# A change to a kernel

A Trainium2 kernel in raw Bass. Each change is traced through the code before it is run; then its result is given, and at the end why.

## The inputs

From the reference program:

~~~python
D_MODEL = 1024
BATCH = 1
SEQ = 256
DEPTH = 2
HEAD_DIM = 64
N_HEADS = D_MODEL // HEAD_DIM
SB_HEADS = N_HEADS // 4
DIL_HEADS = N_HEADS - SB_HEADS
DIL_PATTERNS = ((128, 1), (512, 4), (2048, 16))
DIL_GROUP_HEADS = DIL_HEADS // len(DIL_PATTERNS)
OUT_WIDTH = (SB_HEADS + DIL_GROUP_HEADS) * HEAD_DIM
BLOCK = 128
N_BUCKETS = 32
MAX_DISTANCE = 2048
D_FF = 2816
RWKV_HEAD = 64
RWKV_HEADS = D_MODEL // RWKV_HEAD
D_DECAY_LORA = 64
D_AAA_LORA = 64
D_GATE_LORA = 160
NORM_EPS = 1e-6
GN_EPS = 64e-5
NEG_INF = -1e30
N_EVEN = (DEPTH + 1) // 2
N_ODD = DEPTH // 2
D_PLE = 256
D_POOL = 512
D_CONV = D_MODEL - D_POOL
POOL_WINDOWS = (2, 4, 8, 16)
N_POOL_GROUPS = len(POOL_WINDOWS)
POOL_GROUP_DIM = D_POOL // N_POOL_GROUPS
CONV_WIDTH = 31
D_IN_PROJ = D_POOL + 2 * D_CONV
D_FF_DENSE = 2816
N_EXPERTS = 8
TOP_K = 2
D_FF_EXPERT = 3584
N_DENSE = (DEPTH + 1) // 2
N_MOE = DEPTH // 2
DEEPNORM_ALPHA = (2.0 * DEPTH) ** 0.25
DEEPNORM_BETA = (8.0 * DEPTH) ** -0.25
def setup_inputs(seed=0):
    out = dict(first_inputs(seed))
    for name, value in second_inputs(seed + 1).items():
        if name != "x":
            out[name + "_2"] = value
    return out
def setup_inputs(seed=0):
    import zlib
    import numpy as np
    out = dict(_drawn_inputs(seed))
    spreads = {}
    factors = {'attn_q_norm': 7.901,
     'attn_k_norm': 7.716,
     'rw_w1': 8.0,
     'rw_w2': 8.0,
     'rw_a2': 2.903,
     'rw_kk': 80.579,
     'rw_lnx_b': 8.0,
     'pool_scale_2': 23.347,
     'conv_b_2': 6.582,
     'conv_ln_g_2': 27.573,
     'conv_ln_b_2': 29.994}
    for name, (base, spread) in spreads.items():
        noise = np.random.default_rng([zlib.crc32(name.encode()), seed]).standard_normal(out[name].shape)
        drawn = base * np.exp(spread * noise) if base else spread * noise
        out[name] = __import__('jax').numpy.asarray(drawn.astype(out[name].dtype))
    for name, factor in factors.items():
        out[name] = (out[name] * factor).astype(out[name].dtype)
    return out
~~~

## The kernel

This version passes the check below. Parts that the changes do not touch are left out, as marked.

~~~python
from contextlib import ExitStack
import numpy as np
import concourse.bass as bass
from concourse import mybir
F32 = mybir.dt.float32
F32R = mybir.dt.float32r
ALU = mybir.AluOpType
ACT = mybir.ActivationFunctionType
AX_X = mybir.AxisListType.X
P = 128
D = 1024
T = 256
KT = D // P
TT = T // P
# ... lines 15 to 19 left out
HEAD = 64
SB_HEADS = 4
DIL_HEADS = 12
DIL_PATTERNS = ((128, 1), (512, 4), (2048, 16))
N_GROUPS = len(DIL_PATTERNS)
GROUP_HEADS = DIL_HEADS // N_GROUPS
# ... lines 26 to 28 left out
SCALE = HEAD ** -0.5
# ... lines 30 to 41 left out
HALVES = 4
# ... lines 43 to 66 left out
N_LOGIT = P + 2 * P
def constant_arrays():
    row, col = np.arange(P)[:, None], np.arange(P)[None, :]
    c = np.zeros((P, N_CONST), np.float32)
    def put(name, value):
        at = CONST_AT[name]
# ... lines 73 to 84 left out
    before = (row < col).astype(np.float32)
    stick = np.concatenate([before, np.ones((P, P), np.float32), before], axis=1)
# ... lines 87 to 154 left out
    def step(self, name):
        self.count += 1
        if self.counted:
            assert self.value[name] == self.count, (name, self.value[name], self.count)
        else:
            assert name not in self.value, name
            self.value[name] = self.count
        return self.semaphore, 1
    def at(self, name):
        return self.semaphore, self.value[name] if self.counted else 1
# ... lines 165 to 196 left out
        source, scratch = sb_rounded("source", 2 * KT * T)
        self.source = source[:, 0:KT * T], source[:, KT * T:2 * KT * T]
# ... lines 199 to 202 left out
        self.x, self.xn, self.sq = sb("x_T", KT * T), sb("normed_T", KT * T), sb("squares", KT * T)
# ... lines 204 to 206 left out
        self.std, self.rstd, self.mean = sb("std", T), sb("rstd", T), sb("mean", T)
        self.crowded = sb("crowded", 1, mybir.dt.int32)
        self.bank = [ctx.enter_context(nc.psum_tensor(f"bank{i}", [P, 512], F32)) for i in range(8)]
# ... lines 210 to 212 left out
        self.w_hi_ready, self.w_ready, self.w_read = sem("weights_hi_ready"), sem("weights_ready"), sem("weights_taken")
# ... lines 214 to 216 left out
        self.tables_landed, self.rw_masks_landed = sem("attn_tables_landed"), sem("rwkv_masks_landed")
# ... lines 218 to 220 left out
        self.src_hi, self.src = track("source_hi_ready"), track("source_ready")
        self.all_src_hi, self.all_src = track("all_source_hi_ready"), track("all_source_ready")
        self.x_added, self.x_normed = track("x_added"), track("x_normed")
        self.norm_sums, self.norm_roots, self.normed = track("norm_sums"), track("norm_roots"), track("normed")
        self.ffn, self.all = FfnTracks(track, "ffn"), FfnTracks(track, "all")
        self.at_mm, self.at_act = track("attn_products_done"), track("attn_scalar_done")
        self.at_dve, self.at_pool = track("attn_vector_done"), track("attn_gpsimd_done")
# ... lines 228 to 237 left out
        self.square_sum = track("squares_added")
# ... lines 239 to 247 left out
        self.unit = {(name, i): n for n, (name, i, _) in enumerate(stream)}
        self.halves = [(n, s) for n, (_, _, split) in enumerate(stream) if split for s in range(2)]
        self.half = {(*stream[n][:2], s): j for j, (n, s) in enumerate(self.halves)}
# ... lines 251 to 257 left out
        self.slot, self.landing, self.before = [], [], []
# ... lines 259 to 266 left out
        one = Uncounted()
# ... lines 268 to 274 left out
    def col(self, name, i=0):
        return self.param[:, PARAM_AT[name] + i:PARAM_AT[name] + i + 1]
    def con(self, name):
        at = CONST_AT[name]
        return self.const[:, at:at + dict(CONSTS)[name]]
    def landed(self, n):
        return self.slot_landed[self.slot[n]], self.landing[n]
    def raw_unit(self, name, i, rows=P, cols=UNIT):
        return self.raw_slots[self.slot[self.unit[name, i]]][0:rows, 0:cols]
    def weights(self, j):
        at = slice((j % HALVES) * HALF, (j % HALVES + 1) * HALF)
        return self.w_hi[:, at], self.w_lo[:, at]
    def taken(self, name, i, part=1):
        return self.w_read, self.half[name, i, part] + 1
def blk(tile, k, w=T):
    return tile[:, k * w:(k + 1) * w]
# ... lines 291 to 293 left out
def ahead(k, name, i, part, done, most=HALVES):
    n = k.unit[name, i]
    if part is None:
        before = [j for j, (m, _) in enumerate(k.halves) if m < n]
# ... lines 298 to 303 left out
def split_hi(k, name, i, part=None, most=HALVES):
    for j in ahead(k, name, i, part, k.hi_done, most):
        if j == 0:
            k.act.wait_ge(k.first_landed, 16)
        elif j == 1 or k.halves[j][1] == 0:
            k.act.wait_ge(*k.landed(k.halves[j][0]))
        if j >= HALVES:
            k.act.wait_ge(k.w_read, j - HALVES + 1)
        k.act.copy(k.weights(j)[0], raw_half(k, j)).then_inc(k.w_hi_ready, 1)
        k.hi_done = j + 1
def split_lo(k, name, i, part=None, most=HALVES):
    for j in ahead(k, name, i, part, k.lo_done, most):
        hi, lo = k.weights(j)
        k.dve.wait_ge(k.w_hi_ready, j + 1)
        k.dve.tensor_tensor(lo, raw_half(k, j), hi.bitcast(F32), ALU.subtract).then_inc(k.w_ready, 1)
        k.lo_done = j + 1
def split_both(split, k, name, i):
    split(k, name, i, 0)
    split(k, name, i, 1)
def mm(k, dst, lhsT, rhs, start, stop, shared=False):
    return k.pe.matmul(dst, lhsT, rhs, start=start, stop=stop, skip_group_check=shared)
def mm3(k, dst, w, at, src, src_at, start, stop, shared, moving_weights=False):
    for i, (a, b) in enumerate(((0, 0), (0, 1), (1, 0))):
        lhsT, rhs = (src[b][:, src_at], w[a][:, at]) if moving_weights else (w[a][:, at], src[b][:, src_at])
        ins = mm(k, dst, lhsT, rhs, start and i == 0, stop and i == 2, shared)
    return ins
def source_hi(k, fill, i, piece, width=T, src_hi=None):
    src_hi = src_hi or k.src_hi
    k.act.copy(blk(k.source[0], i, width), piece).then_inc(*src_hi.step((fill, i)))
def source_lo(k, fill, i, piece, width=T, src_hi=None, src=None):
    src_hi, src = src_hi or k.src_hi, src or k.src
    k.dve.wait_ge(*src_hi.at((fill, i)))
    k.dve.tensor_tensor(blk(k.source[1], i, width), piece, blk(k.source[0], i, width).bitcast(F32),
                        ALU.subtract).then_inc(*src.step((fill, i)))
def dense_source(k, part, i):
    return blk(k.source[part], i)
def squares_scalar(k, f, z, n_k, ready):
    for i in range(n_k):
        ready(i)
        k.act.activation(blk(k.sq, i), blk(z, i), ACT.Square).then_inc(*k.norm_roots.step((f, "square", i)))
def squares_tensor(k, f, bank, n_k):
    for i in range(n_k):
        k.pe.wait_ge(*k.norm_roots.at((f, "square", i)))
        ins = mm(k, k.bank[bank][:, 0:T], k.con("ones"), blk(k.sq, i), i == 0, i == n_k - 1)
    ins.then_inc(*k.norm_sums.step((f, "square")))
def root_scalar(k, f, bank, n, eps):
    k.act.wait_ge(*k.norm_sums.at((f, "square")))
    k.act.activation(k.std[:, :], k.bank[bank][:, 0:T], ACT.Sqrt, bias=k.con(eps),
                     scale=1.0 / n).then_inc(*k.norm_roots.step((f, "std")))
def root_vector(k, f):
    k.dve.wait_ge(*k.norm_roots.at((f, "std")))
    k.dve.reciprocal(k.rstd[:, :], k.std[:, :]).then_inc(*k.normed.step((f, "rstd")))
    k.dve.wait_ge(*k.normed.at((f, "rstd")))
def rms_vector(k, f, gain, first):
    root_vector(k, f)
    for i in range(KT):
        k.dve.scalar_tensor_tensor(blk(k.xn, i), blk(k.x, i), k.col(gain, first + i), k.rstd[:, :], ALU.mult,
                                   ALU.mult).then_inc(*k.normed.step((f, i)))
# ... lines 362 to 364 left out
        ins = mm(k, k.bank[bank][:, 0:T], k.con("ones"), blk(z, i), i == 0, i == n_k - 1)
# ... lines 366 to 383 left out
def norm_to_x_scalar(k, f, z, gain, bias, layer):
    layer_norm_scalar(k, f, z, 4, KT)
    for i in range(KT):
        k.act.wait_ge(*k.normed.at((f, "scaled", i)))
        k.act.activation(blk(k.x, i), blk(z, i), ACT.Identity, bias=k.col(bias, layer * KT + i),
                         scale=1.0).then_inc(*k.x_normed.step((f, i)))
# ... lines 390 to 394 left out
def source_from_norm_scalar(k, fill, f, z, bias, layer, high):
    for i in range(KT):
        k.act.wait_ge(*k.normed.at((f, "scaled", i)))
        k.act.activation(high(i), blk(z, i), ACT.Identity, bias=k.col(bias, layer * KT + i),
                         scale=1.0).then_inc(*k.src_hi.step((fill, i)))
    for i in range(KT):
        k.act.activation(blk(k.x, i), blk(z, i), ACT.Identity, bias=k.col(bias, layer * KT + i),
                         scale=1.0).then_inc(*k.x_normed.step((f, i)))
# ... lines 403 to 413 left out
def split_x_scalar(k, fill, x_ready, f, src_hi=None):
    for i in range(KT):
        k.act.wait_ge(*x_ready.at((f, i)))
        source_hi(k, fill, i, blk(k.x, i), src_hi=src_hi)
def split_x_vector(k, fill, src_hi=None, src=None):
    for i in range(KT):
        source_lo(k, fill, i, blk(k.x, i), src_hi=src_hi, src=src)
# ... lines 421 to 477 left out
        bank = unit_banks(k, i)[b][part]
# ... lines 479 to 504 left out
def ffn_vector(k, f, tr, names, first, n, late=False):
# ... lines 506 to 515 left out
    for i in range(n):
# ... lines 517 to 533 left out
        for b in range(2):
# ... lines 535 to 538 left out
            k.dve.tensor_tensor(piece, piece, blk(k.xn, j), ALU.mult).then_inc(*tr.hidden.step((f, i, b, "product")))
# ... lines 540 to 549 left out
def residual_vector(k, f, tr, names, first, n, scale):
    for c in range(KT):
        if c % 2 == 0:
            k.dve.wait_ge(*down_done(k, f, tr, names, first, n, c))
        k.dve.scalar_tensor_tensor(blk(k.x, c), k.bank[c // 2][:, (c % 2) * T:(c % 2 + 1) * T], scale, blk(k.x, c),
                                   ALU.mult, ALU.add).then_inc(*k.x_added.step((f, c)))
def deep_residual_vector(k, f, tr, names, first, n, z):
    for c in range(KT):
        if c % 2 == 0:
            k.dve.wait_ge(*down_done(k, f, tr, names, first, n, c))
        k.dve.scalar_tensor_tensor(blk(z, c), blk(k.x, c), ALPHA, k.bank[c // 2][:, (c % 2) * T:(c % 2 + 1) * T],
                                   ALU.mult, ALU.add).then_inc(*tr.hidden.step((f, "z", c)))
# ... lines 562 to 568 left out
def half_ffn_scalar(k, which, before):
    f = f"half{which}"
    for i in range(KT):
        if before is not None:
            k.act.wait_ge(*k.x_added.at((before, i)))
# ... lines 574 to 580 left out
        k.act.activation(blk(k.source[0], i), blk(k.x, i), ACT.Copy,
                         scale=k.col("ffn_norm", which * KT + i)).then_inc(*k.src_hi.step((f, i)))
    if which == 0:
        for most in (2, 3):
# ... lines 585 to 588 left out
    ffn_scalar(k, f, k.ffn, FFN_NAMES, which * FFN_UNITS, FFN_UNITS, True)
def half_ffn_vector(k, which):
    f = f"half{which}"
    for i in range(KT):
        if which == 0 and i == 2:
            split_lo(k, "ffn_w_gate", 0, 0, 1)
        k.dve.wait_ge(*k.src_hi.at((f, i)))
        k.dve.scalar_tensor_tensor(blk(k.source[1], i), blk(k.x, i), k.col("ffn_norm", which * KT + i),
                                   blk(k.source[0], i).bitcast(F32), ALU.mult, ALU.subtract)\
            .then_inc(*k.src.step((f, i)))
# ... lines 599 to 605 stand in the diff
        k.pool.tensor_tensor(k.sq[:, 0:n * T], k.sq[:, 0:n * T], k.sq[:, n * T:2 * n * T], ALU.add)\
# ... lines 607 to 613 stand in the diff
        for j in range(2):
            for k4 in range(KT // 2):
                kt = s * KT // 2 + k4
                if fill is not None and j == 0:
                    k.pe.wait_ge(*k.src.at((fill, kt)))
                at, src_at = slice(k4 * CHUNK + j * P, k4 * CHUNK + (j + 1) * P), slice(kt * T, (kt + 1) * T)
                if tokens_first:
                    at = slice(k4 * CHUNK, (k4 + 1) * CHUNK)
                    src_at = slice(kt * T + j * P, kt * T + (j + 1) * P)
# ... lines 623 to 628 stand in the diff
        k.pe.wait_ge(k.w_ready, j + 1)
        ready(s)
        for c in range(KT):
            at = (first_block + s) * T
            ins = mm3(k, k.bank[c // 2][:, (c % 2) * T:(c % 2 + 1) * T], k.weights(j), slice(c * P, (c + 1) * P),
                      pair, slice(at, at + T), first and s == 0 and c % 2 == 0, last and s == 1, True)
        ins.then_inc(k.w_read, 1)
class AttentionTiles:
    def __init__(self, k):
        A = KT * T
        self.Q, self.K, self.V = k.arena[:, 0:A], k.arena[:, A:2 * A], k.arena[:, 2 * A:3 * A]
        at = 3 * A
        self.bias = k.arena[:, at:at + GROUP_HEADS * N_GROUPS * N_LOGIT]
        at += GROUP_HEADS * N_GROUPS * N_LOGIT
        self.dmask = k.arena[:, at:at + N_GROUPS * N_LOGIT]
        at += N_GROUPS * N_LOGIT
        self.smask = k.arena[:, at:at + N_LOGIT]
        at += N_LOGIT
        self.merged = k.arena[:, at:at + 4 * T]
        at += 4 * T
# ... lines 649 to 723 stand in the diff
    k.pe.wait_ge(*k.at_act.at(("unit", 2)))
    k.pe.wait_ge(*k.at_dve.at(("weights", h)))
# ... lines 726 to 854 stand in the diff
            k.dve.wait_ge(*k.at_act.at(("root", u)))
            k.dve.reciprocal(s_r, s_s).then_inc(*k.at_dve.step(("root", u)))
# ... lines 857 to 900 stand in the diff
    for tile, name in ((a.bias, "rel_bias"), (a.dmask, "dilated_mask"), (a.smask, "stick_mask")):
        k.pool.dma_start(tile, k.dram[name]).then_inc(k.tables_landed, 16)
    k.pool.wait_ge(k.tables_landed, 48)
    w3 = N_GROUPS * N_LOGIT
# ... lines 905 to 915 stand in the diff
        self.ld, self.r, self.kx, self.a, self.v, self.g = (k.arena[:, i * A:(i + 1) * A] for i in range(6))
        self.xx = self.bonus = k.arena[:, 6 * A:7 * A]
        self.xm = [k.arena[:, 7 * A:8 * A], k.arena[:, 8 * A:9 * A]]
        self.lora = k.arena[:, 9 * A:9 * A + 4 * T]
        self.states = k.arena[:, 9 * A:9 * A + PAIRS * 4 * HEAD]
        at = 9 * A + 4 * T
        self.WC = k.arena[:, at:at + KT * T // RW_CHUNK]
        self.VN = k.arena[:, 10 * A:11 * A]
        self.masks = k.arena[:, ARENA - N_RW_MASK * RW_CHUNK:ARENA]
# ... lines 925 to 935 left out
def rwkv_project_tensor(k, name, u, q, which, src):
# ... lines 937 to 941 left out
    bank = k.bank[4 + q % 4]
    for j in range(2):
        for kt in range(KT):
            if j == 0 and u == 0:
                k.pe.wait_ge(*k.rw_dve.at((which, kt)))
# ... lines 947 to 952 left out
        ins = mm(k, k.bank[u][:, j * T:(j + 1) * T], k.con("head_ones"), blk(src, 2 * u + j), True, True)
# ... lines 954 to 958 left out
def turn_values_tensor(k, t, u, q):
# ... lines 960 to 965 left out
    ins.then_inc(*k.rw_mm.step(("values", u)))
def rwkv_tensor(k):
    t = RwkvTiles(k)
    squares_tensor(k, "rwkv", 4, KT)
    k.pe.wait_ge(*k.norm_roots.at(("rwkv", "std")))
    q = 0
    w_in, w_out = k.raw_unit("lora_in", 0, P, 2 * KT * HEAD), k.raw_unit("lora_out", 0, HEAD, 2 * D)
    k.pe.wait_ge(*k.landed(k.unit["lora_in", 0]))
    for i, which in enumerate((1, 4)):
# ... lines 975 to 996 left out
            head_sums_tensor(k, u - 1, t.kk2, lambda: k.pe.wait_ge(*k.rw_pre_act.at(("squares", u - 1))), "norm")
# ... lines 998 to 1001 left out
            head_sums_tensor(k, 3, t.kk2, lambda: k.pe.wait_ge(*k.rw_pre_act.at(("squares", 3))), "norm")
# ... lines 1003 to 1046 left out
def rwkv_scalar(k):
# ... lines 1048 to 1057 left out
    for i, (dst, offset) in enumerate(((t.ld, "rw_w0"), (t.a, "rw_a0"))):
        for c in range(0, KT, 2):
            k.act.wait_ge(*(k.raw_taken.at(("lora_out", 0)) if i == 1 and c == KT - 2 else k.rw_mm.at(("out", q))))
            for j in range(2):
                ins = k.act.activation(blk(dst, c + j), k.bank[4 + q % 4][:, j * T:(j + 1) * T], ACT.Sigmoid,
                                       bias=k.col(offset, c + j), scale=1.0)
# ... lines 1064 to 1074 left out
        k.act.activation(unit_of(t.grow, u), unit_of(t.cum, u), ACT.Exp, scale=DECAY_SCALE)
        k.act.activation(unit_of(t.ld, u), unit_of(t.ld, u), ACT.Exp, scale=DECAY_SCALE)
        k.act.activation(unit_of(t.cum, u), unit_of(t.cum, u), ACT.Exp, scale=-DECAY_SCALE)\
# ... lines 1078 to 1148 left out
        dve.tensor_scalar(inv, inv, 1e-12, None, ALU.max).then_inc(*ve.step(("most", u)))
# ... lines 1150 to 1152 left out
        dve.tensor_tensor(kk, kk, inv, ALU.mult).then_inc(*ve.step(("unit", u)))
# ... lines 1154 to 1217 left out
        at = 4 * N_MAT * C
# ... lines 1219 to 1225 left out
        self.S = [t.states[:, (slot * 4 + i) * HEAD:(slot * 4 + i + 1) * HEAD] for i in range(4)]
# ... lines 1227 to 1243 left out
    head_ones, ident = k.con("head_ones"), k.con("ident")
# ... lines 1245 to 1247 left out
        for i, src in enumerate((z.bt, z.kt_)):
# ... lines 1249 to 1394 left out
        half = 2 * N_MAT * C
# ... lines 1396 to 1402 left out
        for to, at, mask in ((z.Ti, 0, 8), (z.TiT, P, 2)):
# ... lines 1404 to 1420 left out
        dve.tensor_tensor(piece, piece, dense(b1[:, 0:N_MAT * C // 2], size), ALU.add).then_inc(*d.step((kt, "tt", li)))
# ... lines 1422 to 1448 left out
        ins = dve.tensor_tensor(piece, z.b[c][:, 0:P].rearrange("p (s t) -> p s t", s=TT), piece, ALU.add)
# ... lines 1450 to 1496 left out
    at = ARENA - 4 * TE_TAPS * P
# ... lines 1498 to 1501 left out
        ins = k.pool.tensor_scalar(tap_matrix(k, i), k.con("ident"), k.col("conv_w_2", (layer * CONV_WIDTH + j) * 4 + g),
                                   None, ALU.mult)
# ... lines 1504 to 1506 left out
        at = 0
# ... lines 1508 to 1547 left out
        ins = mm(k, k.bank[g][:, 0:T], w[:, g * P:(g + 1) * P], t.dd[:, g, :], True, True)
# ... lines 1549 to 1563 left out
    for half in range(2):
# ... lines 1565 to 1583 left out
        ins = mm3(k, k.bank[c // 2][:, (c % 2) * T:(c % 2 + 1) * T], k.weights(j), slice(c * P, (c + 1) * P),
                  k.source, slice(kt * T, (kt + 1) * T), kt == 0 and c % 2 == 0, kt == KT - 1, True)
# ... lines 1586 to 1596 left out
        bank, two = k.bank[4 + q % 4], slice(2 * (u % 2) * T, 2 * (u % 2) * T + 2 * T)
# ... lines 1598 to 1620 left out
        k.act.activation(blk(t.y, g), blk(t.y, g), ACT.Silu, bias=k.col("conv_ln_b_2", layer * 4 + g), scale=1.0)\
# ... lines 1622 to 1737 left out
        ins = k.pool.tensor_tensor(t.dd[:, i, :], t.sums[i][:, i, PAD_POOL:UP], t.inv[:, i, :], ALU.mult)
# ... lines 1739 to 2385 left out
def kernel(**inputs):
# ... lines 2387 to 2390 left out
    dram = {name: nc.dram_tensor(f"in_{name}", a.shape, mybir.dt.from_np(a.dtype), kind="ExternalInput").ap()
# ... lines 2392 to 2396 left out
~~~

## The check

Each version is built for the chip and then run in the instruction-level simulator with its race detector on. The run must end, and the outputs must be finite and agree with the reference within bounds. A version can fail by a data race, a semaphore race, a deadlock, NaN or inf, wrong values, a read of memory that it has not written, or a refusal by the build. The simulator fills memory that was never written with NaN and refuses most reads of bytes that still belong to an earlier tile.

## Change 1, to the kernel above

~~~diff
--- before.py
+++ after.py
@@ -599,7 +599,8 @@
     ffn_vector(k, f, k.ffn, FFN_NAMES, which * FFN_UNITS, FFN_UNITS, True)
     residual_vector(k, f, k.ffn, FFN_NAMES, which * FFN_UNITS, FFN_UNITS, 0.5)
 def half_ffn_gpsimd(k, which):
-    f = f"half{which}"
+    squares_gpsimd(k, f"half{which}")
+def squares_gpsimd(k, f):
     n = KT // 2
     k.pool.wait_ge(*k.norm_roots.at((f, "square", KT - 1)))
     while n > 0:
@@ -607,7 +608,7 @@
             .then_inc(*k.square_sum.step((f, n)))
         k.pool.wait_ge(*k.square_sum.at((f, n)))
         n //= 2
-def project_tensor(k, name, i, bank, fill=None, tokens_first=False):
+def project_tensor(k, name, i, bank, fill=None, tokens_first=False, between=None):
     for s in range(2):
         jh = k.half[name, i, s]
         k.pe.wait_ge(k.w_ready, jh + 1)
@@ -623,6 +624,8 @@
                 ins = mm3(k, k.bank[bank][:, j * T:(j + 1) * T], k.weights(jh), at, k.source, src_at,
                           kt == 0 and j == 0, kt == KT - 1, True, tokens_first)
         ins.then_inc(k.w_read, 1)
+        if s == 0 and between is not None:
+            between()
 def row_product_tensor(k, name, i, pair, first_block, ready, first, last):
     for s in range(2):
         j = k.half[name, i, s]
@@ -649,75 +652,105 @@
         self.work = k.arena[:, at:ARENA]
         cols = 2 * N_GROUPS * T + 4
         self.slot = [self.work[:, 8 * T + i * cols:8 * T + (i + 1) * cols] for i in range(4)]
+        self.least_square, self.minus = k.xn[:, 0:T], k.xn[:, T:T + P]
+        self.std_of_token, self.rstd_of_token = k.mean[:, 0:TT], k.mean[:, TT:2 * TT]
     def unit(self, i):
         tile, block = (self.Q, 2 * (i - 2)) if i < 6 else (self.K, 2 * (i - 5))
         return tile[:, block * T:(block + 2) * T]
     def norm_tiles(self, i):
         return [self.work[:, (2 * (i - 3) + j) % 4 * 2 * T:((2 * (i - 3) + j) % 4 + 1) * 2 * T] for j in range(2)]
-NORM_AFTER = {5: (3, 4), 6: (5,), 7: (6,), 8: (7,), 9: (8,), 10: (), 11: ()}
+    def task(self, j, tt):
+        return self.slot[2 * (j % 2) + 1 - tt]
+NORM_AFTER = {5: (3, 4), 6: (5,), 7: (6,), 8: (7,), 9: (8,)}
+BY_TOKENS = (2, 9, 10, 11)
+SUMS_BANK = 3
+TASK_BANKS = {(0, 1): (0, 1), (0, 0): (2,), (1, 1): (6, 7), (1, 0): (3,)}
+OUT_BANKS = (4, 5, 0, 1)
+def unit_bank(i):
+    return 4 + (i if i < 4 else i % 2)
+def unit_before(i):
+    return i - 4 if i < 6 else i - 2
+def task_banks(k, j, tt):
+    return [k.bank[b] for b in TASK_BANKS[j % 2, tt]]
 def attention_tensor(k):
     a = AttentionTiles(k)
-    squares_tensor(k, "attn", 4, KT)
     for i in range(12):
-        if i >= 2:
-            k.pe.wait_ge(*k.at_act.at(("unit", i - 2)))
-        elif i == 0:
-            k.pe.wait_ge(*k.norm_roots.at(("attn", "std")))
-        project_tensor(k, "attn_w_in", i, 4 + i % 2, "attn" if i == 0 else None, i == 2 or i >= 9)
+        if i >= 4:
+            n = unit_before(i)
+            k.pe.wait_ge(*(k.at_dve if n < 2 else k.at_act).at(("unit", n)))
+        project_tensor(k, "attn_w_in", i, unit_bank(i), "attn" if i == 0 else None, i in BY_TOKENS,
+                       (lambda: dilated_logits_tensor(k, a, 1)) if i == 11 else None)
+        if i == 1:
+            token_sums_tensor(k)
         if i == 2:
             for h in range(SB_HEADS):
                 stick_scores_tensor(k, a, h)
-        if i == 3:
+        if i == 4:
             for h in range(SB_HEADS):
                 stick_sums_tensor(k, a, h)
-        if i == 4:
-            for h in range(SB_HEADS):
-                stick_values_tensor(k, a, h)
         for u in NORM_AFTER.get(i, ()):
             if u >= 5:
                 k.pe.wait_ge(*k.at_act.at(("root", u - 2)))
             k.pe.wait_ge(*k.at_pool.at(("squares", u)))
             mm(k, k.bank[6 + u % 2][:, :], k.con("head_ones"), head_square(k, u), True, True)\
                 .then_inc(*k.at_mm.step(("head_sum", u)))
-    for j0 in (0, 2):
-        tasks = [(j, tt) for j in (j0, j0 + 1) for tt in (1, 0)]
-        for slot, (j, tt) in enumerate(tasks):
-            dilated_logits_tensor(k, a, j, tt, slot)
-        for slot, (j, tt) in enumerate(tasks):
-            n = N_GROUPS * (tt + 1)
-            lw = a.slot[slot][:, 0:N_GROUPS * T]
-            k.pe.wait_ge(*k.at_dve.at(("share", j, tt)))
-            for p in range(n):
-                ins = k.pe.transpose(k.bank[2 * slot + p // 4][:, p % 4 * P:(p % 4 + 1) * P], lw[:, p * P:(p + 1) * P],
-                                     k.con("ident"))
-                if p in (3, n - 1):
-                    ins.then_inc(*k.at_mm.step(("turned", j, tt, p // 4)))
-        for slot, (j, tt) in enumerate(tasks):
-            rows = slice(HEAD * (j % 2), HEAD * (j % 2) + HEAD)
-            n = N_GROUPS * (tt + 1)
-            pt = a.slot[slot][:, N_GROUPS * T:2 * N_GROUPS * T]
-            k.pe.wait_ge(*k.at_act.at(("turned", j, tt, (n - 1) // 4)))
-            for p in range(n):
-                g, s_tile = p // (tt + 1), p % (tt + 1)
-                head = SB_HEADS + GROUP_HEADS * g + j
-                ins = mm(k, k.bank[2 * slot][rows, 0:P], a.V[:, s_tile * D + head * HEAD:s_tile * D + (head + 1) * HEAD],
-                         pt[:, p * P:(p + 1) * P], p == 0, p == n - 1)
-            ins.then_inc(*k.at_mm.step(("values", j, tt)))
-    for u in range(2):
-        row_product_tensor(k, "attn_w_out", u, k.source, 2 * u,
-                           lambda s: k.pe.wait_ge(*k.src.at(("merged", 2 * u + s))), u == 0, u == 1)
+        if i == 5:
+            for h in range(SB_HEADS):
+                stick_values_tensor(k, a, h)
+        if i == 10:
+            dilated_logits_tensor(k, a, 0)
+    dilated_turn_tensor(k, a, 0)
+    attention_out_tensor(k, 0, 0, range(0, 4))
+    dilated_values_tensor(k, a, 0)
+    dilated_turn_tensor(k, a, 1)
+    dilated_logits_tensor(k, a, 2)
+    dilated_values_tensor(k, a, 1)
+    dilated_logits_tensor(k, a, 3)
+    attention_out_tensor(k, 0, 1, range(0, 4))
+    dilated_turn_tensor(k, a, 2)
+    dilated_values_tensor(k, a, 2)
+    dilated_turn_tensor(k, a, 3)
+    for tt in range(TT):
+        k.pe.wait_ge(*k.at_act.at(("values", 2, tt)))
+    for s in range(2):
+        attention_out_tensor(k, 0, s, range(4, KT))
+    dilated_values_tensor(k, a, 3)
+    for s in range(2):
+        attention_out_tensor(k, 1, s, range(KT))
+def attention_out_tensor(k, u, s, blocks):
+    j = k.half["attn_w_out", u, s]
+    k.pe.wait_ge(k.w_ready, j + 1)
+    k.pe.wait_ge(*k.src.at(("merged", 2 * u + s)))
+    at = slice((2 * u + s) * T, (2 * u + s + 1) * T)
+    for c in blocks:
+        ins = mm3(k, k.bank[OUT_BANKS[c // 2]][:, (c % 2) * T:(c % 2 + 1) * T], k.weights(j), slice(c * P, (c + 1) * P),
+                  k.source, at, u == 0 and s == 0 and c % 2 == 0, u == 1 and s == 1, True)
+        if u == 1 and s == 1 and c % 2 and c < KT - 1:
+            ins.then_inc(*k.at_mm.step(("out", c // 2)))
+    if KT - 1 in blocks:
+        ins.then_inc(k.w_read, 1)
+def token_sums_tensor(k):
+    bank = k.bank[SUMS_BANK]
+    k.pe.wait_ge(*k.square_sum.at(("attn", 1)))
+    mm(k, bank[:, 0:T], k.con("ones"), blk(k.sq, 0), True, True)
+    for tt in range(TT):
+        ins = mm(k, bank[:, T + tt:T + tt + 1], k.sq[:, tt * P:(tt + 1) * P], k.con("ones")[:, 0:1], True, True)
+    ins.then_inc(*k.norm_sums.step(("attn", "square")))
 def stick_scores_tensor(k, a, h):
     rows, block, bank = slice(HEAD * (h % 2), HEAD * (h % 2) + HEAD), h // 2, k.bank[h]
-    k.pe.wait_ge(*k.at_act.at(("unit", 1)))
-    mm(k, bank[:, 0:T], a.K[rows, block * T:block * T + P], a.Q[rows, block * T:(block + 1) * T], True, True)
+    k.pe.wait_ge(*k.at_dve.at(("unit", 1)))
+    if h == SUMS_BANK:
+        k.pe.wait_ge(*k.norm_roots.at(("attn", "std_of_token")))
+    mm(k, bank[:, 0:T], a.K[rows, block * T:block * T + P], a.Q[rows, block * T:(block + 1) * T], True, False, True)
     mm(k, bank[:, T:N_LOGIT], a.K[rows, block * T + P:(block + 1) * T], a.Q[rows, block * T + P:(block + 1) * T],
-       True, True).then_inc(*k.at_mm.step(("stick", h)))
+       False, False, True).then_inc(*k.at_mm.step(("stick", h)))
 def stick_sums_tensor(k, a, h):
-    bank, soft = k.bank[h], a.slot[h][:, N_LOGIT:2 * N_LOGIT]
-    k.pe.wait_ge(*k.at_dve.at(("soft", h)))
-    mm(k, bank[:, 0:T], k.con("later"), soft[:, 0:T], True, True, True)
-    mm(k, bank[:, P:T], k.con("ones"), soft[:, T:N_LOGIT], False, True, True)
-    mm(k, bank[:, T:N_LOGIT], k.con("later"), soft[:, T:N_LOGIT], False, True, True)\
+    bank, plus, between = k.bank[h], a.slot[h][:, N_LOGIT:2 * N_LOGIT], a.slot[h][:, 2 * N_LOGIT:3 * N_LOGIT]
+    k.pe.wait_ge(*k.at_dve.at(("between", h)))
+    mm(k, bank[:, 0:N_LOGIT], a.minus, plus, False, False, True)
+    mm(k, bank[:, 0:T], k.con("later"), between[:, 0:T], False, False, True)
+    mm(k, bank[:, P:T], k.con("ones"), between[:, T:N_LOGIT], False, True, True)
+    mm(k, bank[:, T:N_LOGIT], k.con("later"), between[:, T:N_LOGIT], False, True, True)\
         .then_inc(*k.at_mm.step(("after", h)))
 def stick_values_tensor(k, a, h):
     rows, bank, wt = slice(HEAD * (h % 2), HEAD * (h % 2) + HEAD), k.bank[h], a.slot[h][:, 3 * N_LOGIT:4 * N_LOGIT]
@@ -726,129 +759,185 @@
     mm(k, bank[rows, 0:T], a.V[:, h * HEAD:(h + 1) * HEAD], wt[:, 0:T], True, False, True)
     mm(k, bank[rows, P:T], a.V[:, D + h * HEAD:D + (h + 1) * HEAD], wt[:, T:N_LOGIT], False, True, True)\
         .then_inc(*k.at_mm.step(("stick_values", h)))
-def dilated_logits_tensor(k, a, j, tt, slot):
+def dilated_logits_tensor(k, a, j):
     rows = slice(HEAD * (j % 2), HEAD * (j % 2) + HEAD)
-    n_keys = P * (tt + 1)
-    per_bank = min(N_GROUPS, 512 // n_keys)
-    if j >= 2:
-        k.pe.wait_ge(*k.at_act.at(("values", j - 2, tt)))
-    elif slot == 0:
-        k.pe.wait_ge(*k.at_act.at(("unit", 11)))
+    if j == 0:
         k.pe.wait_ge(*k.at_dve.at(("normed", 8)))
-    for g in range(N_GROUPS):
-        block = 2 + (GROUP_HEADS * g + j) // 2
-        a0 = (g % per_bank) * n_keys
-        ins = mm(k, k.bank[2 * slot + g // per_bank][:, a0:a0 + n_keys],
-                 a.Q[rows, block * T + tt * P:block * T + (tt + 1) * P], a.K[rows, block * T:block * T + n_keys], True, True)
-    ins.then_inc(*k.at_mm.step(("logits", j, tt)))
+        k.pe.wait_ge(*k.at_act.at(("stick_values", SB_HEADS - 1)))
+    for tt in (1, 0):
+        n_keys = P * (tt + 1)
+        per_bank = min(N_GROUPS, 512 // n_keys)
+        if j >= 2:
+            k.pe.wait_ge(*k.at_act.at(("values", j - 2, tt)))
+        for g in range(N_GROUPS):
+            block = 2 + (GROUP_HEADS * g + j) // 2
+            a0 = (g % per_bank) * n_keys
+            ins = mm(k, task_banks(k, j, tt)[g // per_bank][:, a0:a0 + n_keys],
+                     a.Q[rows, block * T + tt * P:block * T + (tt + 1) * P], a.K[rows, block * T:block * T + n_keys],
+                     True, True)
+        ins.then_inc(*k.at_mm.step(("logits", j, tt)))
+def dilated_turn_tensor(k, a, j):
+    for tt in (1, 0):
+        n, lw = N_GROUPS * (tt + 1), a.task(j, tt)[:, 0:N_GROUPS * T]
+        k.pe.wait_ge(*k.at_dve.at(("share", j, tt)))
+        for p in range(n):
+            ins = k.pe.transpose(task_banks(k, j, tt)[p // 4][:, p % 4 * P:(p % 4 + 1) * P], lw[:, p * P:(p + 1) * P],
+                                 k.con("ident"))
+            if p in (3, n - 1):
+                ins.then_inc(*k.at_mm.step(("turned", j, tt, p // 4)))
+def dilated_values_tensor(k, a, j):
+    rows = slice(HEAD * (j % 2), HEAD * (j % 2) + HEAD)
+    for tt in (1, 0):
+        n, pt = N_GROUPS * (tt + 1), a.task(j, tt)[:, N_GROUPS * T:2 * N_GROUPS * T]
+        k.pe.wait_ge(*k.at_act.at(("turned", j, tt, (n - 1) // 4)))
+        for p in range(n):
+            g, s_tile = p // (tt + 1), p % (tt + 1)
+            head = SB_HEADS + GROUP_HEADS * g + j
+            ins = mm(k, task_banks(k, j, tt)[0][rows, 0:P],
+                     a.V[:, s_tile * D + head * HEAD:s_tile * D + (head + 1) * HEAD], pt[:, p * P:(p + 1) * P],
+                     p == 0, p == n - 1)
+        ins.then_inc(*k.at_mm.step(("values", j, tt)))
 def head_square(k, u):
     i = (u - 3) % 4
     return k.sq[:, i * 2 * T:(i + 1) * 2 * T]
 def attention_scalar(k):
     a = AttentionTiles(k)
-    squares_scalar(k, "attn", k.x, KT, lambda i: k.act.wait_ge(*k.x_added.at(("half0", i))))
-    root_scalar(k, "attn", 4, D, "eps_rms")
     for i in range(KT):
-        k.act.wait_ge(*k.normed.at(("attn", i)))
-        source_hi(k, "attn", i, blk(k.xn, i))
+        k.act.wait_ge(*k.x_added.at(("half0", i)))
+        k.act.activation(blk(k.source[0], i), blk(k.x, i), ACT.Copy, scale=k.col("mix_norm", i))\
+            .then_inc(*k.src_hi.step(("attn", i)))
+    squares_scalar(k, "attn", k.x, KT, lambda i: None)
+    k.act.mul(a.minus, k.con("ident"), -1.0).then_inc(*k.at_act.step("minus"))
     for i in range(12):
-        split_both(split_hi, k, "attn_w_in", i)
-        k.act.wait_ge(*k.taken("attn_w_in", i))
-        if i == 2 or i >= 9:
+        split_hi(k, "attn_w_in", i, 0)
+        if i == 3:
+            for h in range(SB_HEADS):
+                soft = a.slot[h][:, 0:N_LOGIT]
+                k.act.wait_ge(*k.at_act.at(("exp", h)))
+                k.act.activation(soft, soft, ACT.Ln, bias=k.con("one"), scale=1.0).then_inc(*k.at_act.step(("ln", h)))
+        if i == 11:
+            dilated_exp_scalar(k, a, 0)
+        split_hi(k, "attn_w_in", i, 1)
+        if i == 1:
+            root_scalar(k, "attn", SUMS_BANK, D, "eps_rms")
+            k.act.activation(a.std_of_token, k.bank[SUMS_BANK][:, T:T + TT], ACT.Sqrt, bias=k.con("eps_rms"), scale=1.0 / D)\
+                .then_inc(*k.norm_roots.step(("attn", "std_of_token")))
+        bank = k.bank[unit_bank(i)]
+        if i in BY_TOKENS:
+            k.act.wait_ge(*k.taken("attn_w_in", i))
+            if i == BY_TOKENS[0]:
+                k.act.wait_ge(*k.normed.at(("attn", "rstd_of_token")))
             block = 0 if i == 2 else i - 8
             for tt in range(TT):
-                ins = k.act.copy(a.V[:, tt * D + block * T:tt * D + (block + 1) * T],
-                                 k.bank[4 + i % 2][:, tt * T:(tt + 1) * T])
-        else:
-            ins = k.act.copy((a.Q, a.K)[i][:, 0:2 * T] if i < 2 else a.unit(i), k.bank[4 + i % 2][:, :])
-        ins.then_inc(*k.at_act.step(("unit", i)))
+                ins = k.act.activation(a.V[:, tt * D + block * T:tt * D + (block + 1) * T], bank[:, tt * T:(tt + 1) * T],
+                                       ACT.Copy, scale=a.rstd_of_token[:, tt:tt + 1])
+            ins.then_inc(*k.at_act.step(("unit", i)))
+        elif i >= 2:
+            k.act.wait_ge(*k.taken("attn_w_in", i))
+            k.act.copy(a.unit(i), bank[:, :])
+            if i >= 7:
+                k.act.wait_ge(*k.at_mm.at(("head_sum", i - 4)))
+            k.act.activation(head_square(k, i), bank[:, :], ACT.Square).then_inc(*k.at_act.step(("unit", i)))
         if i == 2:
             for h in range(SB_HEADS):
-                absz = a.slot[h][:, 0:N_LOGIT]
+                soft = a.slot[h][:, 0:N_LOGIT]
                 k.act.wait_ge(*k.at_mm.at(("stick", h)))
-                k.act.activation(absz, k.bank[h][:, 0:N_LOGIT], ACT.Abs, scale=SCALE)\
-                    .then_inc(*k.at_act.step(("abs", h)))
+                k.act.activation(soft, k.bank[h][:, 0:N_LOGIT], ACT.Abs).then_inc(*k.at_act.step(("abs", h)))
+            for h in range(SB_HEADS):
+                soft = a.slot[h][:, 0:N_LOGIT]
                 k.act.wait_ge(*k.at_act.at(("abs", h)))
-                k.act.activation(absz, absz, ACT.Exp, scale=-1.0).then_inc(*k.at_act.step(("exp", h)))
-        if i == 3:
+                k.act.activation(soft, soft, ACT.Exp, scale=-1.0).then_inc(*k.at_act.step(("exp", h)))
+        if i == 4:
             for h in range(SB_HEADS):
-                absz = a.slot[h][:, 0:N_LOGIT]
-                k.act.wait_ge(*k.at_act.at(("exp", h)))
-                k.act.activation(absz, absz, ACT.Ln, bias=k.con("one"), scale=1.0).then_inc(*k.at_act.step(("ln", h)))
-            for h in range(SB_HEADS):
-                k.act.wait_ge(*k.at_dve.at(("lead", h)))
-                k.act.activation(a.slot[h][:, 3 * N_LOGIT:4 * N_LOGIT], a.slot[h][:, 2 * N_LOGIT:3 * N_LOGIT], ACT.Exp)\
+                k.act.wait_ge(*k.at_mm.at(("after", h)))
+                k.act.activation(a.slot[h][:, 3 * N_LOGIT:4 * N_LOGIT], k.bank[h][:, 0:N_LOGIT], ACT.Exp)\
                     .then_inc(*k.at_act.step(("weights", h)))
-        if i == 4:
+        for u in NORM_AFTER.get(i, ()):
+            if u >= 5:
+                k.act.wait_ge(*k.at_dve.at(("root", u - 2)))
+            k.act.wait_ge(*k.at_mm.at(("head_sum", u)))
+            k.act.activation(a.norm_tiles(u)[0], k.bank[6 + u % 2][:, :], ACT.Sqrt, scale=1.0 / HEAD)\
+                .then_inc(*k.at_act.step(("root", u)))
+        if i == 5:
             for h in range(SB_HEADS):
                 rows = slice(HEAD * (h % 2), HEAD * (h % 2) + HEAD)
                 k.act.wait_ge(*k.at_mm.at(("stick_values", h)))
                 k.act.copy(a.merged[rows, h // 2 * T:(h // 2 + 1) * T], k.bank[h][rows, 0:T])\
                     .then_inc(*k.at_act.step(("stick_values", h)))
-        for u in NORM_AFTER.get(i, ()):
-            if u >= 5:
-                k.act.wait_ge(*k.at_dve.at(("root", u - 2)))
-            k.act.wait_ge(*k.at_mm.at(("head_sum", u)))
-            k.act.activation(a.norm_tiles(u)[0], k.bank[6 + u % 2][:, :], ACT.Sqrt, bias=k.con("eps_rms"),
-                             scale=1.0 / HEAD).then_inc(*k.at_act.step(("root", u)))
-    for j0 in (0, 2):
-        tasks = [(j, tt) for j in (j0, j0 + 1) for tt in (1, 0)]
-        for slot, (j, tt) in enumerate(tasks):
-            width = N_GROUPS * P * (tt + 1)
-            w4 = a.slot[slot]
-            small = w4[:, 2 * N_GROUPS * T:2 * N_GROUPS * T + 4]
-            k.act.wait_ge(*k.at_dve.at(("least", j, tt)))
-            k.act.activation(w4[:, 0:width], w4[:, 0:width], ACT.Exp, bias=small[:, 1:2], scale=1.0,
-                             accum_out=small[:, 2:3]).then_inc(*k.at_act.step(("exp", j, tt)))
-        for slot, (j, tt) in enumerate(tasks):
-            n = N_GROUPS * (tt + 1)
-            pt = a.slot[slot][:, N_GROUPS * T:2 * N_GROUPS * T]
-            for p0 in range(0, n, 4):
-                m = min(4, n - p0)
-                k.act.wait_ge(*k.at_mm.at(("turned", j, tt, p0 // 4)))
-                k.act.copy(pt[:, p0 * P:(p0 + m) * P], k.bank[2 * slot + p0 // 4][:, 0:m * P])\
-                    .then_inc(*k.at_act.step(("turned", j, tt, p0 // 4)))
-        for slot, (j, tt) in enumerate(tasks):
-            rows = slice(HEAD * (j % 2), HEAD * (j % 2) + HEAD)
+    for i in range(2):
+        k.act.wait_ge(*k.at_act.at(("stick_values", 2 * i + 1)))
+        source_hi(k, "merged", i, blk(a.merged, i))
+    for j in range(GROUP_HEADS):
+        dilated_turn_scalar(k, a, j)
+        if j + 1 < GROUP_HEADS:
+            dilated_exp_scalar(k, a, j + 1)
+        rows = slice(HEAD * (j % 2), HEAD * (j % 2) + HEAD)
+        for tt in (1, 0):
             at = (2 + j // 2) * T + tt * P
             k.act.wait_ge(*k.at_mm.at(("values", j, tt)))
-            k.act.copy(a.merged[rows, at:at + P], k.bank[2 * slot][rows, 0:P])\
+            k.act.copy(a.merged[rows, at:at + P], task_banks(k, j, tt)[0][rows, 0:P])\
                 .then_inc(*k.at_act.step(("values", j, tt)))
-    for i in range(4):
-        k.act.wait_ge(*k.at_act.at(("stick_values", 2 * i + 1) if i < 2 else ("values", 2 * i - 3, 0)))
-        source_hi(k, "merged", i, blk(a.merged, i))
+        if j % 2:
+            k.act.wait_ge(*k.at_act.at(("values", j, 0)))
+            source_hi(k, "merged", 2 + j // 2, blk(a.merged, 2 + j // 2))
     for u in range(2):
         split_both(split_hi, k, "attn_w_out", u)
+def dilated_exp_scalar(k, a, j):
+    for tt in (1, 0):
+        width, w4 = N_GROUPS * P * (tt + 1), a.task(j, tt)
+        small = w4[:, 2 * N_GROUPS * T:2 * N_GROUPS * T + 4]
+        k.act.wait_ge(*k.at_dve.at(("least", j, tt)))
+        k.act.activation(w4[:, 0:width], w4[:, 0:width], ACT.Exp, bias=small[:, 1:2], scale=1.0,
+                         accum_out=small[:, 2:3]).then_inc(*k.at_act.step(("exp", j, tt)))
+def dilated_turn_scalar(k, a, j):
+    for tt in (1, 0):
+        n, pt = N_GROUPS * (tt + 1), a.task(j, tt)[:, N_GROUPS * T:2 * N_GROUPS * T]
+        for p0 in range(0, n, 4):
+            m = min(4, n - p0)
+            k.act.wait_ge(*k.at_mm.at(("turned", j, tt, p0 // 4)))
+            k.act.copy(pt[:, p0 * P:(p0 + m) * P], task_banks(k, j, tt)[p0 // 4][:, 0:m * P])\
+                .then_inc(*k.at_act.step(("turned", j, tt, p0 // 4)))
 def attention_vector(k):
     a = AttentionTiles(k)
-    rms_vector(k, "attn", "mix_norm", 0)
     for i in range(KT):
-        source_lo(k, "attn", i, blk(k.xn, i))
-    k.dve.wait_ge(k.tables_landed, 48)
+        k.dve.wait_ge(*k.src_hi.at(("attn", i)))
+        k.dve.scalar_tensor_tensor(blk(k.source[1], i), blk(k.x, i), k.col("mix_norm", i),
+                                   blk(k.source[0], i).bitcast(F32), ALU.mult, ALU.subtract)\
+            .then_inc(*k.src.step(("attn", i)))
     for i in range(12):
-        split_both(split_lo, k, "attn_w_in", i)
+        split_lo(k, "attn_w_in", i, 0)
         if i == 3:
+            k.dve.wait_ge(k.tables_landed, 48)
             for h in range(SB_HEADS):
-                absz, soft, lead = (a.slot[h][:, n * N_LOGIT:(n + 1) * N_LOGIT] for n in range(3))
-                z = k.bank[h][:, 0:N_LOGIT]
+                soft, plus, between = (a.slot[h][:, n * N_LOGIT:(n + 1) * N_LOGIT] for n in range(3))
                 k.dve.wait_ge(*k.at_act.at(("ln", h)))
-                k.dve.tensor_scalar(soft, z, SCALE, 0.0, ALU.mult, ALU.max).then_inc(*k.at_dve.step(("soft0", h)))
-                k.dve.tensor_scalar(lead, z, SCALE, 0.0, ALU.mult, ALU.min).then_inc(*k.at_dve.step(("lead0", h)))
-                k.dve.wait_ge(*k.at_dve.at(("lead0", h)))
-                k.dve.tensor_tensor(soft, soft, absz, ALU.add).then_inc(*k.at_dve.step(("soft1", h)))
-                k.dve.tensor_tensor(lead, lead, absz, ALU.subtract).then_inc(*k.at_dve.step(("lead1", h)))
-                k.dve.wait_ge(*k.at_dve.at(("soft1", h)))
-                k.dve.tensor_tensor(soft, soft, a.smask, ALU.mult).then_inc(*k.at_dve.step(("soft", h)))
+                k.dve.scalar_tensor_tensor(plus, k.bank[h][:, 0:N_LOGIT], 0.0, soft, ALU.max, ALU.add)\
+                    .then_inc(*k.at_dve.step(("plus", h)))
             for h in range(SB_HEADS):
-                lead = a.slot[h][:, 2 * N_LOGIT:3 * N_LOGIT]
-                k.dve.wait_ge(*k.at_mm.at(("after", h)))
-                k.dve.tensor_tensor(lead, lead, k.bank[h][:, 0:N_LOGIT], ALU.subtract)\
-                    .then_inc(*k.at_dve.step(("lead", h)))
-        if i == 4:
+                soft, plus, between = (a.slot[h][:, n * N_LOGIT:(n + 1) * N_LOGIT] for n in range(3))
+                k.dve.wait_ge(*k.at_dve.at(("plus", h)))
+                k.dve.scalar_tensor_tensor(between, plus, -1.0, a.smask, ALU.mult, ALU.mult)\
+                    .then_inc(*k.at_dve.step(("between", h)))
+        if i == 5:
             for h in range(SB_HEADS):
                 wt = a.slot[h][:, 3 * N_LOGIT:4 * N_LOGIT]
                 k.dve.wait_ge(*k.at_act.at(("weights", h)))
                 k.dve.tensor_tensor(wt, wt, a.smask, ALU.mult).then_inc(*k.at_dve.step(("weights", h)))
+        if i == 11:
+            k.dve.wait_ge(*k.at_pool.at("bias"))
+            dilated_logits_vector(k, a, 0)
+        split_lo(k, "attn_w_in", i, 1)
+        if i == 1:
+            root_vector(k, "attn")
+            k.dve.wait_ge(*k.norm_roots.at(("attn", "std_of_token")))
+            k.dve.reciprocal(a.rstd_of_token, a.std_of_token).then_inc(*k.normed.step(("attn", "rstd_of_token")))
+            for u, tile in ((0, a.Q), (1, a.K)):
+                for b in range(2):
+                    ins = k.dve.scalar_tensor_tensor(blk(tile, b), blk(k.bank[unit_bank(u)], b), SCALE if u == 0 else 1.0,
+                                                     k.rstd[:, :], ALU.mult, ALU.mult)
+                ins.then_inc(*k.at_dve.step(("unit", u)))
+            k.dve.scalar_tensor_tensor(a.least_square, k.std[:, :], 1e-6, k.std[:, :], ALU.mult, ALU.mult)\
+                .then_inc(*k.normed.step(("attn", "least_square")))
         for u in NORM_AFTER.get(i, ()):
             s_s, s_r = a.norm_tiles(u)
             unit = a.unit(u)
@@ -857,44 +946,52 @@
             k.dve.wait_ge(*k.at_dve.at(("root", u)))
             k.dve.scalar_tensor_tensor(unit, unit, k.col("attn_q_norm" if u < 6 else "attn_k_norm"), s_r, ALU.mult,
                                        ALU.mult).then_inc(*k.at_dve.step(("normed", u)))
-    k.dve.wait_ge(*k.at_pool.at("bias"))
-    for j0 in (0, 2):
-        tasks = [(j, tt) for j in (j0, j0 + 1) for tt in (1, 0)]
-        for slot, (j, tt) in enumerate(tasks):
-            n_keys = P * (tt + 1)
-            width, per_bank = N_GROUPS * n_keys, min(N_GROUPS, 512 // n_keys)
-            w4 = a.slot[slot]
-            small = w4[:, 2 * N_GROUPS * T:2 * N_GROUPS * T + 4]
-            off = (j * N_GROUPS * N_LOGIT) + (0 if tt == 0 else N_GROUPS * P)
-            k.dve.wait_ge(*k.at_mm.at(("logits", j, tt)))
-            for i, a0 in enumerate(range(0, width, per_bank * n_keys)):
-                n_c = min(per_bank * n_keys, width - a0)
-                ins = k.dve.scalar_tensor_tensor(w4[:, a0:a0 + n_c], k.bank[2 * slot + i][:, 0:n_c], SCALE,
-                                                 a.bias[:, off + a0:off + a0 + n_c], ALU.mult, ALU.add)
-            ins.then_inc(*k.at_dve.step(("logits", j, tt)))
-            k.dve.wait_ge(*k.at_dve.at(("logits", j, tt)))
-            k.dve.tensor_reduce(small[:, 0:1], w4[:, 0:width], AX_X, ALU.max).then_inc(*k.at_dve.step(("most", j, tt)))
-            k.dve.wait_ge(*k.at_dve.at(("most", j, tt)))
-            k.dve.tensor_scalar(small[:, 1:2], small[:, 0:1], -1.0, None, ALU.mult)\
-                .then_inc(*k.at_dve.step(("least", j, tt)))
-        for slot, (j, tt) in enumerate(tasks):
-            width = N_GROUPS * P * (tt + 1)
-            w4 = a.slot[slot]
-            small = w4[:, 2 * N_GROUPS * T:2 * N_GROUPS * T + 4]
-            k.dve.wait_ge(*k.at_act.at(("exp", j, tt)))
-            k.dve.reciprocal(small[:, 3:4], small[:, 2:3]).then_inc(*k.at_dve.step(("inverse", j, tt)))
-            k.dve.wait_ge(*k.at_dve.at(("inverse", j, tt)))
-            k.dve.tensor_scalar(w4[:, 0:width], w4[:, 0:width], small[:, 3:4], None, ALU.mult)\
-                .then_inc(*k.at_dve.step(("share", j, tt)))
-    for i in range(4):
+    dilated_share_vector(k, a, 0)
+    dilated_logits_vector(k, a, 1)
+    for i in range(2):
         source_lo(k, "merged", i, blk(a.merged, i))
+    dilated_share_vector(k, a, 1)
+    dilated_logits_vector(k, a, 2)
+    dilated_share_vector(k, a, 2)
+    dilated_logits_vector(k, a, 3)
+    source_lo(k, "merged", 2, blk(a.merged, 2))
+    dilated_share_vector(k, a, 3)
+    source_lo(k, "merged", 3, blk(a.merged, 3))
     for u in range(2):
         split_both(split_lo, k, "attn_w_out", u)
     for c in range(KT):
-        if c == 0:
+        if c == KT - 2:
             k.dve.wait_ge(*k.taken("attn_w_out", 1))
-        k.dve.scalar_tensor_tensor(blk(k.x, c), k.bank[c // 2][:, (c % 2) * T:(c % 2 + 1) * T], 1.0, blk(k.x, c),
+        elif c % 2 == 0:
+            k.dve.wait_ge(*k.at_mm.at(("out", c // 2)))
+        k.dve.scalar_tensor_tensor(blk(k.x, c), k.bank[OUT_BANKS[c // 2]][:, (c % 2) * T:(c % 2 + 1) * T], 1.0, blk(k.x, c),
                                    ALU.mult, ALU.add).then_inc(*k.x_added.step(("attn", c)))
+def dilated_logits_vector(k, a, j):
+    for tt in (1, 0):
+        n_keys = P * (tt + 1)
+        width, per_bank = N_GROUPS * n_keys, min(N_GROUPS, 512 // n_keys)
+        w4 = a.task(j, tt)
+        small = w4[:, 2 * N_GROUPS * T:2 * N_GROUPS * T + 4]
+        off = (j * N_GROUPS * N_LOGIT) + (0 if tt == 0 else N_GROUPS * P)
+        k.dve.wait_ge(*k.at_mm.at(("logits", j, tt)))
+        for i, a0 in enumerate(range(0, width, per_bank * n_keys)):
+            n_c = min(per_bank * n_keys, width - a0)
+            ins = k.dve.scalar_tensor_tensor(w4[:, a0:a0 + n_c], task_banks(k, j, tt)[i][:, 0:n_c], SCALE,
+                                             a.bias[:, off + a0:off + a0 + n_c], ALU.mult, ALU.add)
+        ins.then_inc(*k.at_dve.step(("logits", j, tt)))
+        k.dve.wait_ge(*k.at_dve.at(("logits", j, tt)))
+        k.dve.tensor_reduce(small[:, 0:1], w4[:, 0:width], AX_X, ALU.max).then_inc(*k.at_dve.step(("most", j, tt)))
+        k.dve.wait_ge(*k.at_dve.at(("most", j, tt)))
+        k.dve.tensor_scalar(small[:, 1:2], small[:, 0:1], -1.0, None, ALU.mult).then_inc(*k.at_dve.step(("least", j, tt)))
+def dilated_share_vector(k, a, j):
+    for tt in (1, 0):
+        width, w4 = N_GROUPS * P * (tt + 1), a.task(j, tt)
+        small = w4[:, 2 * N_GROUPS * T:2 * N_GROUPS * T + 4]
+        k.dve.wait_ge(*k.at_act.at(("exp", j, tt)))
+        k.dve.reciprocal(small[:, 3:4], small[:, 2:3]).then_inc(*k.at_dve.step(("inverse", j, tt)))
+        k.dve.wait_ge(*k.at_dve.at(("inverse", j, tt)))
+        k.dve.tensor_scalar(w4[:, 0:width], w4[:, 0:width], small[:, 3:4], None, ALU.mult)\
+            .then_inc(*k.at_dve.step(("share", j, tt)))
 def attention_gpsimd(k):
     a = AttentionTiles(k)
     k.pool.wait_ge(k.w_read, 8)
@@ -905,11 +1002,13 @@
     for j in range(GROUP_HEADS):
         ins = k.pool.tensor_tensor(a.bias[:, j * w3:(j + 1) * w3], a.bias[:, j * w3:(j + 1) * w3], a.dmask, ALU.add)
     ins.then_inc(*k.at_pool.step("bias"))
+    squares_gpsimd(k, "attn")
+    k.pool.wait_ge(*k.normed.at(("attn", "least_square")))
     for u in range(3, 9):
+        square = head_square(k, u).rearrange("p (b t) -> p b t", b=2)
+        least = a.least_square.rearrange("p (o t) -> p o t", o=1).to_broadcast([P, 2, T])
         k.pool.wait_ge(*k.at_act.at(("unit", u)))
-        if u >= 7:
-            k.pool.wait_ge(*k.at_mm.at(("head_sum", u - 4)))
-        k.pool.tensor_tensor(head_square(k, u), a.unit(u), a.unit(u), ALU.mult).then_inc(*k.at_pool.step(("squares", u)))
+        k.pool.tensor_tensor(square, square, least, ALU.add).then_inc(*k.at_pool.step(("squares", u)))
 class RwkvTiles:
     def __init__(self, k):
         A = KT * T
~~~

### Trace

1. Hunks in order.
 - `squares_gpsimd` is split out of `half_ffn_gpsimd`.
 - `project_tensor` gains `between`.
 - `AttentionTiles` puts `least_square` and `minus` in `k.xn`, and the token std and rstd in `k.mean`.
 - Unit banks become 4..7, then 4/5; there are also `SUMS_BANK`, `TASK_BANKS` and `OUT_BANKS`.
 - Stick logits now accumulate in banks 0..3.
 - Dilated work is re-pipelined on PE, ACT and DVE.
 - The output projection uses banks 4, 5, 0, 1, with new `("out", c//2)` steps.
 - The normalisation moves behind the projection; Pool adds `least` to the squares.

2. Is the algebra the same? The source is now x·gain, without rstd.
 - Units 0 and 1 are multiplied by `k.rstd`, unit 0 also by SCALE, so dropping `scale=SCALE` from Abs and the DVE lines matches.
 - V units take `rstd_of_token` as a per-partition scale.
 - For units 3..8, u·rstd/sqrt(mean(u²)·rstd²+eps) equals u/sqrt(mean(u²)+eps·std²). `least_square` is 1e-6·std², added to each of 64 squares and divided by HEAD, and the Sqrt drops its bias. Equal.

3. Stick algebra: `plus` = max(z,0)+ln(1+exp(-|z|)) and `between` = -plus·smask. The bank collects z, -I·plus, and `later`/`ones` times `between`. The old lead was min(z,0) minus ln, which is z-plus. The values agree.

4. Do the has_written bits survive from scores to sums?
 - `True, False, True` on 0:256 clears the whole bank, then sets those columns. The second matmul with start False on 256:384 finds clear bits and overwrites.
 - The Trainium skill says that a matmul without `first_mm` adds where the bit is set, and that ScalarE and VectorE do not change bits; it also allows a synchronised mid-group read.
 - In i=2..4 nothing else starts in banks 0..3, so all 384 columns add. Bank 3's token sums come before its scores.

5. Token sums: Pool's tree runs n=4,2,1 into block 0, and PE waits `("attn", 1)`. Bank 3 columns 0:256 and 256, 257 are written, each with start True; clearing bits leaves data. ACT reads both after `norm_sums`. For h=3, PE waits `"std_of_token"`, which follows the std read on ACT's FIFO queue. Closed.

6. Can DVE read banks 4 and 5 early at i=1? It waits std, which follows `norm_sums`, incremented after projects 0 and 1 on PE; the skill says that MATMULs complete in program order. Projects 4 and 5 wait `at_dve` units 0 and 1; projects 6.. wait ACT unit i-2. Head sum 3 takes bank 7 after Pool's square 3, hence after ACT unit 3 read it; head sum 4 takes bank 6 after unit 4, later than unit 2.

7. Who writes the new tiles before use?
 - `minus` is written by ACT after all eight `x_added` waits; PE reads it after `between`, which needs `ln`, a later count on `at_act`.
 - `least_square` is awaited by Pool.
 - `head_square(3)` overwrites `k.sq` only after ACT has passed `norm_sums`, so token sums have finished.
 - For i≥7 ACT waits head_sum i-4 before the Square.

8. Middle trip i=5. PE order: project, head sums 3 and 4, then stick values. Pool needs units 3 and 4, both earlier on ACT. DVE masks weights before `split_lo(5,1)`; ACT writes weights at i=4 from PE's `after`, which needs DVE's i=3 block. ACT performs roots before `stick_values`, matching PE. No cycle.

9. Trips 10 and 11. Logits 0 wait `normed` 8 and `stick_values` 3, so banks 0, 1, 2 and also 3, 6, 7 are free (root 8 follows root 7). ACT at i=11 waits `least` 0 between its splits; DVE produces it after `split_lo(11,0)` from PE logits issued after project 10. PE's half (11,0) is already split. Logits 1 run without further waits and use the freed banks.

10. Is there a deadlock at `attention_out_tensor(k, 0, 0, range(0, 4))`? It waits `w_ready` for the first `attn_w_out` half, while ACT names that weight only after the dilated loop, and that loop waits `values` 0, behind this call on PE. So it needs `ahead` to run past the named half. The deciding lines of `ahead` are left out. Printed evidence: `most=HALVES`, the call with `0, 0, 1` for one half, and `for most in (2, 3)` all fit a window of `most` halves starting at the named one. Under that reading, half 23 (11,1) reaches 26, covering (0,0), (0,1) and (1,0), needing `w_read` ≥ 23 (counting from attention's first half), met once (11,0) is taken. Only (1,1) remains for the end, and it is consumed last. The order fits that window exactly, but stays unproved.

11. The rest of the pipeline under that reading.
 - PE turn 0 waits share 0; DVE then does logits 1 and `source_lo` merged 0, with `src_hi` given by ACT right after the loop.
 - Values 0 need ACT's turn 0; turn 1 needs share 1, from exp 1, issued by ACT before it waits values 0.
 - Logits 2 wait values 0; logits 3 wait values 1, and ACT reaches that after exp 2, which needs PE logits 2, already issued.
 - Share 3 needs exp 3, which ACT issues before values 2. Every dependency points backward.

12. Slots and sources. Task j=0/2 uses slots 0 and 1, j=1/3 slots 2 and 3. DVE's logits 2 write into slot 0 follows PE logits 2, hence turn 0's reads. `pt` of j=2 is written after turn 2, later than values 0. Merged source block 0 is overwritten after `taken` for unit 11, which ACT awaits since 11 is in `BY_TOKENS`. V units 9..11 precede the turned copies on ACT.

13. Output banks. Banks 4 and 5 start after `src` merged 0, hence after units 10 and 11 were read. Banks 0 and 1 start after `("values", 2, tt)`; ACT has read the turned copy in bank 1 earlier. Starts occur only at u=0, s=0, even c, and odd c overwrites cleared bits. `w_read` rises once per half, in order. DVE waits out 0, 1, 2, then `taken` for c=6. It reads bank 4 while PE writes others.

14. Operand rules: each `scalar_tensor_tensor` has at most one PSUM tensor; Pool's operands are all in SBUF. The broadcast view with step 0 is a read. Column outputs of width 1 are fp32.

15. Weighing: no certain fault appears. The riskiest point is the early `attn_w_out` wait, closed only by the apparent look-ahead of `most=HALVES`; if that were absent, the result would be a deadlock. The riskiest new access is the accumulation onto stick logits, closed by the single start in `stick_scores_tensor`. The forecast is a pass.

Verdict before the run: it passes the check (chance of passing: 80 in 100).

### Result

The version failed with a data race.

~~~text
RaceCondition: Single-core race (core 0)
WRITE(source) without proper synchronization with prior op READ(source) which is PE instruction #2042, but this WRITE is only synchronized with PE instructions through #2030.
Prior Instruction I-2334 :  PE Matmult out=[dt.float32@bank1_set+256:[[512, 128], [1, 256]]] in=[dt.float32r@source_set+768:[[4096, 128], [1, 256]], dt.float32r@weights_lo_set+1920:[[4096, 128], [1, 128]]] start_tensor_calc=False stop_tensor_calc=True tile_size=(128, 128) tile_position=(0, 0)  update:S[weights_taken]++1
Current Instruction I-36050 : ACT Activation wait:S[x_added]>=12 out=[dt.float32r@source_set+768:[[4096, 128], [1, 256]]] in=[dt.float32@x_T_set+768:[[2048, 128], [1, 256]], 0, dt.float32@params_set+11:[[562, 128], [1, 1]], 0] func=ActivationFunctionType.Copy  update:S[source_hi_ready]++1
~~~

## Trying a fix

The prior read is PE's last output matmul in `attention_out_tensor(k, 1, 1, range(KT))`: c=7 uses `OUT_BANKS[3]` = 1 at column 256, source columns 3*T=768, and raises `weights_taken`. The current write is `half_ffn_scalar`, i=3, likely for which=1. It waits `x_added` 12: half0 gives 8 and `("attn", 3)` is the fourth after them. The change lets DVE add c=2 and 3 after `("out", 1)`, at PE #2030; c=4..7, three matmuls each, end at #2042. Before, DVE's c=0 waited for the whole `attn_w_out`. Blocks 0..2 are read before `("out", 0)`, blocks 4..7 not at all here. The low block 3 has the same hazard, but DVE writes it after `src_hi`. ACT must therefore wait `taken("attn_w_out", 1)` before block 3; waiting there keeps DVE's staged additions.

~~~diff
--- before.py
+++ after.py
@@ -571,4 +571,6 @@
     for i in range(KT):
         if before is not None:
+            if before == "attn" and i == 3:
+                k.act.wait_ge(*k.taken("attn_w_out", 1))
             k.act.wait_ge(*k.x_added.at((before, i)))
         elif i == 0:
~~~

ACT's block 3 write now follows the increment on PE #2042, and DVE's low write follows it through `src_hi`. No semaphore count changes. PE reaches that increment without anything from the next half FFN, since ACT has already issued every `attn_w_out` split, so no cycle appears. The left-out caller should pass `"attn"`, as `x_added` 12 requires. The remaining risk is another race in the large change that this one hid, perhaps in left-out lines. Chance of passing: 84 in 100.

The patched version passed the check.

The pass confirms that ordering block 3's write after `taken("attn_w_out", 1)` closes the race, and that the left-out caller passes `"attn"`, which the try inferred; the version was not run on a chip. It cures the fault. ACT runs in order, so blocks 4 and 5 also give up their early start, though nothing here still reads them. DVE could instead wait at c=3 (not run), which would hold its additions for c=3, 4 and 5 until PE has finished `attn_w_out`. The try was wrong that the low block 3 has the same hazard: DVE itself waits `taken("attn_w_out", 1)` before c=6, ahead of its low writes for the next half FFN, so only ACT's write of the high block raced.

## Why change 1 failed

The rule is the checker's: a write must be ordered after every earlier read of the same bytes by another engine. Here ACT's wait on `x_added` covers PE's work only through #2030, the `("out", 1)` increment that DVE had waited for. The Trainium skill's architecture overview calls unsynchronised access by independent engines a real hazard, so a chip could read overwritten data, depending on timing (not run). Before the change, DVE waited `taken("attn_w_out", 1)` at `c == 0`, so every `x_added` of attention came after all the reads of `source`.

The trace in hindsight. Step 13 went wrong: "DVE waits out 0, 1, 2, then `taken` for c=6. It reads bank 4 while PE writes others." It tested the weakened wait for the PSUM banks alone and assumed that nothing else hung on it. Step 12 checked when merged data may enter `source`, not when the next stage may overwrite it.

The printed `half_ffn_scalar` shows the consumer: it waits `k.x_added.at((before, i))` and then writes `blk(k.source[0], i)`. Setting each i against the reads that remain after its `out` step would have shown the gap at i=3.

The false statement is step 15's "no certain fault appears", and that step therefore ranked the wrong risks. The look-ahead worry of step 10 did not come about: the failing run reached the last `attn_w_out` matmul, and the patched version ran to the end.

To carry over. When one wait for a whole stage is replaced by a wait per output block, follow the increments released early to every later consumer, and check what it overwrites against operands that the remaining blocks still read, not only the output banks.
